# A change to a kernel

A Trainium2 kernel in Tile. Each change is traced through the code before it is run; then its result is given, and at the end why.

## The inputs

From the reference program:

~~~python
D_MODEL = 1024
BATCH = 1
SEQ = 256
DEPTH = 1
MIX_W = D_MODEL
HEAD_DIM = 64
ATTN_W = MIX_W // 2
N_ATTN_HEADS = ATTN_W // HEAD_DIM
N_KV_HEADS = 2
KV_W = N_KV_HEADS * HEAD_DIM
WINDOW = 128
BLOCK = 128
RET_W = MIX_W - ATTN_W
N_RET_HEADS = 4
RET_HEAD_DIM = RET_W // N_RET_HEADS
RET_CHUNK = 128
IN_W = ATTN_W + 2 * KV_W + 4 * RET_W
D_FF = 2816
CONV_WIDTH = 3
RMS_EPS = 1e-6
GN_EPS = 1e-6
MASK_VALUE = -1e30
CHUNK = 64
N_HEADS_A = 4
HEAD_DIM_A = 64
WIDTH_A = N_HEADS_A * 2 * HEAD_DIM_A
Q_BLOCK = 128
N_HEADS_B = 8
HEAD_DIM_B = 64
WIDTH_B = N_HEADS_B * HEAD_DIM_B
N_PREV_CHUNKS = 8
REL_CLIP = 128
IN_COLS = 3 * WIDTH_A + 3 * WIDTH_B + 2 * D_MODEL
N_EXPERTS = 32
TOP_K = 4
D_FF_2 = 1024
SWIGLU_ALPHA = 1.702
SWIGLU_LIMIT = 7.0
EXPERT_BLOCK = 128
DEEPNORM_ALPHA = (2 * DEPTH) ** 0.25
DEEPNORM_BETA = (8 * DEPTH) ** -0.25
LN_EPS = 1e-5
_drawn_inputs = setup_inputs
def setup_inputs(seed=0):
    out = dict(first_inputs(seed))
    for name, value in second_inputs(seed + 1).items():
        if name != "x":
            out[name + "_2"] = value
    return out
def setup_inputs(seed=0):
    import zlib
    import numpy as np
    out = dict(_drawn_inputs(seed))
    spreads = {}
    factors = {'mix_post_norm': 2.766,
     'ffn_pre_norm': 2.836,
     'conv_b': 5.997,
     'ffn_post_norm': 4.146,
     'b_gate_2': 8.0,
     'lambda_q1_2': 8.0,
     'lambda_k1_2': 8.0,
     'lambda_q2_2': 64.0,
     'lambda_k2_2': 52.688,
     'subln_w_2': 7.486,
     'rel_bias_2': 8.0,
     'w_branch_b_2': 2.949,
     'ln1_b_2': 2.677,
     'b_router_2': 19.418,
     'b_exp_in_2': 26.366,
     'b_exp_out_2': 8.0,
     'ln2_b_2': 2.85}
    for name, (base, spread) in spreads.items():
        noise = np.random.default_rng([zlib.crc32(name.encode()), seed]).standard_normal(out[name].shape)
        drawn = base * np.exp(spread * noise) if base else spread * noise
        out[name] = __import__('jax').numpy.asarray(drawn.astype(out[name].dtype))
    for name, factor in factors.items():
        out[name] = (out[name] * factor).astype(out[name].dtype)
    return out
~~~

## The kernel

This version passes the check below. Parts that the changes do not touch are left out, as marked.

~~~python
import math
from contextlib import ExitStack
import numpy as np
import concourse.bass as bass
import concourse.tile as tile
from concourse import mybir
F32 = mybir.dt.float32
F32R = mybir.dt.float32r
I32 = mybir.dt.int32
U32 = mybir.dt.uint32
AF = mybir.ActivationFunctionType
OP = mybir.AluOpType
AX = mybir.AxisListType
PSUM = bass.MemoryType.PSUM
ACT, DVE = mybir.EngineType.Activation, mybir.EngineType.DVE
D = 1024
S = 256
FF = 2816
NU = FF // 256
E = 32
# ... lines 21 to 27 stand in the diff
NPRE = 11 + 4 + 3 * NU + 20 + 4 + 4
ALPHA = 2.0 ** 0.25
LAM_INIT = 0.2
NEG = -1.0e30
C_MIXPRE, C_CONV, C_BGATE, C_SUBLN, C_LN1G, C_LN1B = 0, 8, 184, 200, 201, 209
NCOLV = 217
# ... lines 34 to 87 stand in the diff
                for c, n in ((0, 1024), (1024, 1024)) if i <= self.end - TAIL else ((0, 1024), (1024, 512), (1536, 512)):
# ... lines 89 to 103 stand in the diff
    return SLOTS[r // 2]
def build(nc, tc, ctx, a, dbg=None):
    V, A, T, G = nc.vector, nc.scalar, nc.tensor, nc.gpsimd
    def pool(stack, name, bufs=1, **kw):
        return stack.enter_context(tc.tile_pool(name=name, bufs=bufs, **kw))
    def show(name, ap):
        if dbg is not None and name in dbg:
# ... lines 111 to 130 stand in the diff
    V.memset(ones, 1.0)
    mhalf = keep.tile([128, 8], F32)
    V.memset(mhalf, -0.5)
    xp = ExitStack()
# ... lines 135 to 141 stand in the diff
        return tc.manual_schedule(engines={ACT, DVE})
    def after(*ins):
        stack = ExitStack()
        for x in ins:
            stack.enter_context(tc.issue_after(x.ins))
        return stack
    half = [slice(c, c + 512) for c in (0, 512)]
# ... lines 149 to 152 left out
    def mean_square(p, s, junk, eps, name):
        ss = p.tile([128, 1], F32, name=name + "s")
        A.activation(junk, s, AF.Square, accum_out=ss)
        V.tensor_scalar(ss, ss, 1.0 / D, eps, op0=OP.mult, op1=OP.add)
        return rsqrt(p, ss, 1, name)
    def split(src, hi, lo):
        return (A.activation(hi, src, AF.Copy),
                V.tensor_tensor(lo, src, hi.bitcast(F32), op=OP.subtract))
    def split_scaled(src, scale, hi, lo):
        return (A.activation(hi, src, AF.Copy, scale=scale),
                V.scalar_tensor_tensor(lo, src, scale, hi.bitcast(F32), op0=OP.mult, op1=OP.subtract))
    recent, turned, powed, squared = [None], [None], [None], [None]
    def to_feature_major(ps, src, hi, lo, k0, nk, scale=None, ts=(0, 1)):
        for t in ts:
            for k in range(k0, k0 + nk, 4):
# ... lines 168 to 171 left out
                if scale is None:
                    last = split(p, h, l)
                else:
                    last = split_scaled(p, scale, h, l)
        return last
    def proj_t(ps, w, xh, xl, nk=8, m0=0, nm=2, step=8):
        wh, wl = (x.rearrange("p (k c) -> p k c", k=nk) for x in w)
        p = ps.tile([128, nm, 256], F32, name="b")
        for k0 in range(0, nk, step):
            for i, (x, y) in enumerate(((wh, xh), (wh, xl), (wl, xh)) if step < 8 else ((wh, xh), (wl, xh), (wh, xl))):
                for m in range(nm):
                    c = slice((m0 + m) * 128, (m0 + m + 1) * 128)
# ... lines 184 to 192 left out
    def tile_n(p, w, xh, xl, t, c0=0, cols=256):
        wh, wl = (x.rearrange("p (k c) -> p k c", k=8) for x in w)
        r = slice(t * 128, (t + 1) * 128)
        for i, (x, y) in enumerate(((xh, wh), (xl, wh), (xh, wl))):
            for k in range(8):
                last = T.matmul(p[:, t, :], x[:, k, r], y[:, k, c0:c0 + cols], start=i == t == k == 0,
                                stop=i == 2 and k == 7, skip_group_check=True)
        return last
    def rows_n(acc, w, xh, xl, k0, first, last, ts=(0, 1)):
        wh, wl = (x.rearrange("p (k c) -> p k c", k=2) for x in w)
        order = [(kk, t) for kk in range(2) for t in ts]
        if last:
            order.sort(key=lambda o: o[1])
        for kk, t in order:
                r = slice(t * 128, (t + 1) * 128)
                for j, (x, y) in enumerate(((xh, wh), (xh, wl), (xl, wh))):
                    for n in range(2):
                        done = T.matmul(acc[t][n], x[:, k0 + kk, r], y[:, kk, n * 512:(n + 1) * 512],
                                        start=first and kk == 0 and j == 0, stop=last and kk == 1 and j == 2)
# ... lines 212 to 214 left out
    def bcast_row(p, r, name):
        t = p.tile([128, D], F32, name=name, bufs=1)
        nc.gpsimd.dma_start(t, a["rowv"][r:r + 1, :].to_broadcast([128, D]))
        return t
    def softmax_rows(p, s, nh, lo, n, sinks=None):
# ... lines 220 to 226 left out
        for h in range(nh):
            A.activation(s[:, h, lo:lo + n], s[:, h, lo:lo + n], AF.Exp, bias=nm[:, h:h + 1],
                         accum_out=sm[:, h:h + 1])
        if sinks is not None:
            es = p.tile([128, nh], F32, name="es")
            V.tensor_tensor(es, sinks, mx, op=OP.subtract)
            A.activation(es, es, AF.Exp)
# ... lines 234 to 237 left out
    def attention_pt(ps, p, pn, heads):
        pt = p.tile([128, len(heads), 384], F32, name="pt", bufs=2)
        for i, h in enumerate(heads):
# ... lines 241 to 244 left out
            (A.copy if i % 2 else V.tensor_copy)(pt[:, i, :], b)
        return pt
    pre = ExitStack()
    act = pool(pre, "act", 2, side="right")
# ... lines 249 to 251 left out
    def over_tokens(p, rs, name):
        b = ps.tile([128, 256], F32, name="b")
        for t, r in enumerate(rs):
            dg = p.tile([128, 128], F32, name="dg", bufs=2)
            V.tensor_scalar(dg, ident, r, None, op0=OP.mult)
            T.matmul(b[:, t * 128:(t + 1) * 128], ones, dg, start=True, stop=True)
        o = p.tile([128, 256], F32, name=name, bufs=1)
        A.copy(o, b)
        return o
    def over(x, n):
        return x[:, None, :].to_broadcast([128, n, 256])
    xh = act.tile([128, 8, 256], F32R, name="ah")
    xl = act.tile([128, 8, 256], F32R, name="al")
    xp4 = [ps.tile([128, 2, 256], F32, name="b") for _ in range(4)]
# ... lines 266 to 268 left out
    def upper(k):
# ... lines 270 to 272 left out
        else:
            A.activation(xh[:, k, :], src, AF.Copy, scale=f)
# ... lines 275 to 277 left out
    with tc.manual_schedule(engines={ACT, DVE, mybir.EngineType.Pool}):
        for c in range(2):
            for k in range(4 * c, 4 * c + 4):
                upper(k)
            ws.cut_in(1024 * c, 1024 * c + 512)
            for k in range(4 * c, 4 * c + 4):
                lower(k)
            start = ws.cut_in(1024 * c + 512, 1024 * c + 1024)
# ... lines 286 to 345 left out
        V.tensor_tensor(re, e, cb, op=OP.mult)
        V.tensor_tensor(t1, o, sb, op=OP.mult)
        V.tensor_tensor(re, re, t1, op=OP.subtract)
        V.tensor_tensor(ro, o, cb, op=OP.mult)
        t1 = w1.tile([128, 2, 256], F32, name="t1")
        V.tensor_tensor(t1, e, sb, op=OP.mult)
        V.tensor_tensor(ro, ro, t1, op=OP.add)
# ... lines 353 to 379 left out
    def decayed(h):
# ... lines 381 to 386 left out
        kq = w1.tile([128, 384], F32, name="kq", bufs=2)
        V.tensor_tensor(kq, b, decay[:, h, :], op=OP.mult)
        return kq
    def retained(h, kq):
# ... lines 391 to 395 left out
        A.copy(on[:, :, h, :], b)
# ... lines 397 to 418 left out
    for c in range(2):
        p = proj_n(ps, ws.next(), xh, xl)
        th = gr[:, :, c * 256:(c + 1) * 256]
        for t in range(2):
            A.activation(th[:, t, :], p[:, t, :], AF.Tanh, scale=hr[:, t:t + 1])
        V.scalar_tensor_tensor(th, th, 1.0, p, op0=OP.add, op1=OP.mult)
# ... lines 425 to 433 left out
    with after(recent[0]):
        rows_n(acc, ws.next(), mh, ml, 0, True, False)
    second = ws.next()
# ... lines 437 to 439 left out
    late = [ws.next(), ws.next()]
# ... lines 441 to 444 left out
    st2 = ExitStack()
    w2 = pool(st2, "w2", 2, side="right")
    row0, rowf = bcast_row(w2, 0, "ra"), bcast_row(w2, 9, "rb")
    xw = w2.tile([128, 2, D], F32, name="xw", bufs=1)
    for t in range(2):
        V.tensor_tensor(xw[:, t, :], xn[:, t, :], rowf, op=OP.mult)
    V.tensor_tensor(rowf, row0, rowf, op=OP.mult)
    def weighed(t, row, name):
        sq = w2.tile([128, D], mybir.dt.bfloat16, name="sq", bufs=1)
        tmp = w2.tile([128, D], F32, name="tmp", bufs=1)
        ss = w2.tile([128, 2], F32, name=f"{name}{t}s")
        for n in range(2):
            squared[0] = A.activation(sq[:, half[n]], acc[t][n], AF.Square, accum_out=ss[:, n:n + 1])
            V.tensor_tensor(tmp[:, half[1 - n]], acc[t][1 - n], row[:, half[1 - n]], op=OP.mult)
        V.tensor_scalar(ss[:, 0:1], ss[:, 0:1], 1.0 / D, 1e-6, op0=OP.mult, op1=OP.add)
        V.scalar_tensor_tensor(ss[:, 0:1], ss[:, 1:2], 1.0 / D, ss[:, 0:1], op0=OP.mult, op1=OP.add)
# ... lines 461 to 463 left out
    ws.split(1)
# ... lines 465 to 469 left out
    r1.append(r)
    summed(0, tmp)
    tmp, r = weighed(1, rowf, "r1")
    r1.append(r)
    for t in range(2):
        if t:
            summed(1, tmp)
        with after(squared[0]):
            ws.behind = to_feature_major(ps, lambda t, k: xw[:, t, k * 128:(k + 1) * 128], fh, fl, 0, 8, ts=(t,))
        ws.split(1 + t)
    rs = []
    for t in range(2):
        tmp = w2.tile([128, D], F32, name="tmp", bufs=1)
# ... lines 483 to 485 left out
        sq = w2.tile([128, D], mybir.dt.bfloat16, name="sq", bufs=1)
        rs.append(mean_square(w2, xn[:, t, :], sq, 1e-6, f"r2{t}"))
# ... lines 488 to 492 left out
        V.tensor_tensor(o, p, over(rt, 2), op=OP.mult)
        return o
    def conv(p, m, tile_i, out):
        c = C_CONV + 4 * tile_i
        A.activation(out[:, m, :], p[:, m, :], AF.Identity, scale=colv[:, c + 2:c + 3], bias=colv[:, c + 3:c + 4])
# ... lines 498 to 501 left out
    def down(i):
        yh, yl = ys.pop(i)
        rows_n(acc, ws.next(), yh, yl, 0, i == 0, i == NU - 1)
    for i in range(NU):
        pg = proj_t(ps, ws.next(), fh, fl, step=8 if i else 4)
        if i == 0:
            pv = proj_t(ps, ws.next(), fh, fl)
# ... lines 509 to 513 left out
        A.activation(cg, cg, AF.Gelu_apprx_tanh)
        pv = scaled(proj_t(ps, ws.next(), fh, fl) if i else pv)
# ... lines 516 to 518 left out
        V.tensor_tensor(cv, cv, cg, op=OP.mult)
        yh = w2.tile([128, 2, 256], F32R, name="yh", bufs=3)
        yl = w2.tile([128, 2, 256], F32R, name="yl", bufs=3)
        split(cv, yh, yl)
        ys[i] = yh, yl
        if i > 1:
            down(i - 2)
    with after(powed[0]):
        row1, lg, lb = bcast_row(w2, 1, "rc"), bcast_row(w2, 2, "ra"), bcast_row(w2, 3, "rb")
    hh = act.tile([128, 8, 256], F32R, name="ah")
# ... lines 529 to 535 stand in the diff
    wv = [ws.next(0), ws.next(0)]
    pv = [ps.tile([128, 2, 256], F32, name="b") for _ in wv]
    for t in range(2):
        for j in range(2):
            with after(*[back] if t else ()):
                back = rows_n(acc, late[j], *parts[j], 0, False, j == 1, (t,))
# ... lines 542 to 544 left out
        V.tensor_scalar(nmu, xs2[:, t:t + 1], -1.0 / D, None, op0=OP.mult)
        ve = w2.tile([128, 1], F32, name=f"lv{t}")
        sq = w2.tile([128, D], mybir.dt.bfloat16, name="sq", bufs=1)
        A.activation(sq, xn[:, t, :], AF.Square, bias=nmu, accum_out=ve)
        V.scalar_tensor_tensor(hg[:, t, :], xn[:, t, :], nmu, lg, op0=OP.add, op1=OP.mult)
        V.tensor_scalar(ve, ve, 1.0 / D, 1e-5, op0=OP.mult, op1=OP.add)
        lr = rsqrt(w2, ve, 1, f"lr{t}")
        V.scalar_tensor_tensor(xn[:, t, :], hg[:, t, :], lr, lb, op0=OP.mult, op1=OP.add)
        ws.behind = to_feature_major(ps, lambda t, k: xn[:, t, k * 128:(k + 1) * 128], hh, hl, 0, 8, ts=(t,))
        for p, w in zip(pv, wv):
            tile_n(p, w, hh, hl, t)
    close(st2)
# ... lines 557 to 563 stand in the diff
    w1 = pool(st4, "w4", side="right")
    lamt = w1.tile([128, 4, 64], F32, name="lamt")
    nc.gpsimd.dma_start(lamt.rearrange("p a b -> p (a b)"), a["small"][0:1, 8:264].to_broadcast([128, 256]))
    lp = w1.tile([128, 2, 64], F32, name="junk")
    ls = w1.tile([128, 2], F32, name="ls")
    V.tensor_tensor(lp, lamt[:, 0:4:2, :], lamt[:, 1:4:2, :], op=OP.mult)
    V.tensor_reduce(ls, lp, axis=AX.X, op=OP.add)
    with tc.issue_after(ws.behind[0].ins):
        A.activation(ls, ls, AF.Exp)
# ... lines 573 to 577 left out
    bg = w1.tile([128, 16], F32, name="bg")
    V.tensor_scalar(bg, colv[:, C_BGATE:C_BGATE + 16], 0.5, None, op0=OP.mult)
    def qk_t(name):
        o = w1.tile([128, 4, 256], F32, name=name)
        for c in range(2):
            p = proj_t(ps, ws.next(), hh, hl)
            A.copy(o[:, 2 * c:2 * c + 2, :], p)
        return o
    def v_n(o, c, p=None):
        V.tensor_copy(o[:, :, c * 256:(c + 1) * 256], p or proj_n(ps, ws.next(), hh, hl))
# ... lines 588 to 594 stand in the diff
    qA, kA = qk_t("q"), qk_t("k")
    sa = w1.tile([128, 8, 384], F32, name="sc")
    def alibi_tab(m, i):
        tb = w1.tile([128, 2, 256], F32, name="bias", bufs=3)
# ... lines 599 to 613 left out
    for g in range(2):
# ... lines 615 to 623 left out
        for t in range(2):
            for i in range(2):
                h = 2 * g + i
                junk = w1.tile([128, 128], F32, name="junk")
                A.activation(junk, b[:, t, i, :], AF.Square, accum_out=ssq[:, t * 4 + h:t * 4 + h + 1])
    def toep_tab(m, i):
        tb = w1.tile([128, 2, 256], F32, name="bias", bufs=3)
# ... lines 631 to 652 left out
    mo = pool(ctx, "mo")
    hn = mo.tile([128, 2, D], F32, name="hn")
# ... lines 655 to 670 left out
    over = mo.tile([E, E], I32, name="over")
    most = mo.tile([E, 1], I32, name="most")
    V.memset(gtok[:, :, :, 1], 0.0)
    for t in range(2):
        V.tensor_scalar(gtok[:, t, :, 1], gtok[:, t, :, 1], tok[:, t:t + 1], None, op0=OP.add)
# ... lines 676 to 683 stand in the diff
    br = rp.tile([128, E], F32, name="br")
    nc.gpsimd.dma_start(br, a["small"][0:1, 264:296].to_broadcast([128, E]))
    upper = rp.tile([128, 128], F32, name="upper")
    nc.gpsimd.dma_start(upper, a["tab"][:, T_U:T_U + 128])
    for k in range(8):
# ... lines 689 to 692 left out
    for c in range(2):
        wa, wb = ws.next(), ws.next()
        for mm in range(2):
            m = 4 * c + 2 * mm
# ... lines 697 to 710 stand in the diff
    for k in range(8):
        T.matmul(cs, ones, wrg[:, :, k, :], start=k == 0, stop=k == 7)
    cr = rp.tile([128, 2, E], F32, name="cr")
    V.tensor_copy(cr, cs)
    V.tensor_tensor(cr[:, 1, :], cr[:, 1, :], br, op=OP.add)
    acc = sums(pacc)
    for j in range(2):
        rows_n(acc, ws.next(), mgh, mgl, 2 * j, j == 0, False)
    late = [ws.next(), ws.next(2)]
# ... lines 720 to 722 left out
    junk = act.tile([128, D], F32, name="al")
# ... lines 724 to 728 left out
    def normed(t, *ins):
        for c in half:
            if t and not c.start:
                A.activation(hn[:, t, c], hn[:, t, c], AF.Copy, scale=lr[t])
                G.tensor_tensor(hn[:, t, c], hn[:, t, c], ln[:, 1, c], op=OP.add)
                continue
            with after(*ins):
                V.scalar_tensor_tensor(hn[:, t, c], hn[:, t, c], lr[t], ln[:, 1, c], op0=OP.mult, op1=OP.add)
    def chosen(t):
        V.scalar_tensor_tensor(logits[:, t, :], cr[:, 0, :], nmu[:, t:t + 1], raw[t], op0=OP.mult, op1=OP.add)
# ... lines 739 to 741 left out
        V.tensor_tensor(oneh[:, t], iota[:, None, 0:E].to_broadcast([128, K4, E]),
                        i8[:, t, 0:K4, None].to_broadcast([128, K4, E]), op=OP.is_equal)
        return V.tensor_reduce(sel[:, t, :], oneh[:, t].rearrange("p k e -> p e k"), axis=AX.X, op=OP.add)
    def one_hots(r0, pos):
        c = caps(r0)
        oh = mo.tile([128, 2, 2, 128 // c, c], F32, name="oneh")
        for t in range(2):
            for i in range(2):
                last = V.tensor_scalar(oh[:, t, i], iota[:, None, 1:c + 1].to_broadcast([128, 128 // c, c]),
                                       pos[:, t, r0 + i:r0 + i + 1], None, op0=OP.is_equal)
        return oh, last
    raw = []
    for t in range(2):
# ... lines 755 to 760 left out
        mean = V.tensor_scalar(nmu[:, t:t + 1], zs[:, t, 0:1], zs[:, t, 1:2], -1.0 / D, op0=OP.add, op1=OP.mult)
        for k0 in (0, 4):
# ... lines 763 to 767 left out
            else:
                copied = A.copy(zt[:, k0:k0 + 4, t * 128:(t + 1) * 128], p)
        ve = rp.tile([128, 1], F32, name=f"ve{t}")
        with after(*[copied] if t else ()):
            A.activation(junk, xn[:, t, :], AF.Square, bias=nmu[:, t:t + 1], accum_out=ve)
        V.tensor_scalar(ve, ve, 1.0 / D, 1e-5, op0=OP.mult, op1=OP.add)
        lr.append(rsqrt(rp, ve, 1, f"l1{t}"))
# ... lines 775 to 777 left out
        raw.append(b)
        V.scalar_tensor_tensor(hn[:, t, :], xn[:, t, :], nmu[:, t:t + 1], ln[:, 0, :], op0=OP.add, op1=OP.mult)
# ... lines 780 to 782 left out
    last = chosen(1)
# ... lines 784 to 789 left out
    normed(1, last)
# ... lines 791 to 796 left out
    with after(done):
        V.tensor_tensor(ex, v8[:, :, 0:K4], v8[:, :, 0:1].to_broadcast([128, 2, K4]), op=OP.subtract)
    A.activation(ex, ex, AF.Exp)
    sm = rp.tile([128, 2], F32, name="sme")
    V.tensor_reduce(sm, ex, axis=AX.X, op=OP.add)
    V.reciprocal(sm, sm)
    V.tensor_tensor(ex, ex, sm[:, :, None].to_broadcast([128, 2, K4]), op=OP.mult)
    V.tensor_tensor(oneh.rearrange("p t k e -> p (t k) e"), oneh.rearrange("p t k e -> p (t k) e"),
                    ex.rearrange("p t k -> p (t k)")[:, :, None].to_broadcast([128, 8, E]), op=OP.mult)
# ... lines 806 to 811 left out
    em = pool(ctx, "em", 4, space=PSUM)
    macc = pool(ctx, "macc", 1, space=PSUM)
    acc = sums(macc)
    scr = [acc[t][n] for t in range(2) for n in range(2)]
    def sort_experts():
        sp = mo
        b = scr[0][:, 0:2 * E].rearrange("p (i e) -> p i e", i=2)
        for i, (x, y) in enumerate(((sel, ones), (ones, sel))):
            for t in range(2):
                T.matmul(b[0:E, i, :], x[:, t, :] if i == 0 else x[:, 0:E], y[:, 0:E] if i == 0 else y[:, t, :],
# ... lines 822 to 832 stand in the diff
                        op=OP.is_gt)
        b = scr[1][:, 0:2]
        T.matmul(b, key[:, 2:6, :].rearrange("p a e -> p (a e)"), ones[0:E, 0:2], start=True, stop=True)
        rank = sp.tile([128, 1], F32, name="rank")
        V.tensor_copy(rank, b[:, 0:1])
        perm = sp.tile([128, 4 * E], F32, name="perm")
        V.tensor_scalar(perm, places, rank, None, op0=OP.is_equal)
        V.tensor_copy(key[:, 6, :], sortc[:, 1:2].to_broadcast([E, E]))
        b = scr[2][0:E, 0:2 * E].rearrange("p (i e) -> p i e", i=2)
        T.matmul(b[:, 0, :], key[:, 6, :], perm[0:E, 0:E], start=True, stop=True)
# ... lines 843 to 845 left out
        V.tensor_scalar(over, cn, 0.0, None, op0=OP.max)
        V.tensor_reduce(most, over, axis=AX.X, op=OP.max)
        b = scr[3][:, 0:128]
        T.transpose(b, pg.rearrange("p j t e -> p (j t e)"), ident)
        pgt = ep.tile([128, 128], F32, name="pgt", bufs=1)
# ... lines 851 to 864 left out
        bw = ep.tile([128, D], F32, name="xs", bufs=3)
        for t in range(2):
            nc.gpsimd.dma_start(bw[64 + t * E:64 + (t + 1) * E, :], a["bout"])
        for n in range(2):
            for t in range(2):
                r = slice(64 + t * E, 64 + (t + 1) * E)
                T.matmul(acc[t][n], pgt[r, :], bw[r, n * 512:(n + 1) * 512], start=False, stop=False,
                         skip_group_check=True)
        for t in range(2):
            yield
# ... lines 875 to 883 stand in the diff
        c = caps(r0)
        oh, _ = first if r0 == 0 else one_hots(r0, posm)
        xs = [ep.tile([128, 8, c], F32, name="xs", bufs=3) for _ in range(2)]
        for i in range(2):
            slots_of[r0 + i] = [xs[i]]
        per = min(8, 256 // c)
        for at, k0 in enumerate(range(0, 8, per)):
            b = (em.tile([128, 512], F32, name="m") if r0 else scr[at])[:, 0:per * 2 * c]
            b = b.rearrange("p (k i c) -> p k i c", k=per, i=2)
            for kk in range(per):
                f = slice((k0 + kk) * 128, (k0 + kk + 1) * 128)
                for t in range(2):
                    T.matmul(b[:, kk], hn[:, t, f], oh[:, t, :, 0, :], start=t == 0, stop=t == 1)
            for i in range(2):
                (A.copy if i else V.tensor_copy)(xs[i][:, k0:k0 + per], b[:, :, i, :])
            yield
        for i in range(2):
# ... lines 901 to 904 left out
            gs = ep.tile([128, 2], F32, name="gs", bufs=5)
            V.tensor_copy(gs, b)
            V.tensor_scalar(gs[:, 0:1], gs[:, 0:1], 0.5, None, op0=OP.mult)
            so = ep.tile([128, 256], F32R, name="so", bufs=3)
            V.tensor_scalar(so, iota[:, 0:S], gs[:, 1:2], None, op0=OP.is_equal)
            slots_of[r0 + i] += gs[:, 0:1], so
    def hidden(xs, c):
        n = 128 // c
        b = em.tile([128, 512], F32, name="m")
        for kh in range(2):
            w = ws.next().rearrange("p (k c) -> p k c", k=4)
# ... lines 916 to 920 left out
        h = ep.tile([128, 512], F32, name="hs")
        A.copy(h, b)
        return h
    def gated(r, f, h, c):
# ... lines 925 to 931 left out
        gu = ep.tile([128, 2, 2, c], F32, name="gu", bufs=1)
        both = gu.rearrange("p j i c -> p (j i) c")
        V.tensor_tensor(both, p[:, :, 0:c], bexp[:, r, f].rearrange("p j i -> p (j i)")[:, :, None].to_broadcast([128, 4, c]),
# ... lines 935 to 938 left out
        V.tensor_scalar(gs, gs, 7.0, None, op0=OP.min)
        th = ep.tile([128, 2, c], F32, name="th")
        A.activation(th, gs, AF.Tanh, scale=0.851)
        V.tensor_scalar(us, us, 8.0, -6.0, op0=OP.min, op1=OP.max)
        V.scalar_tensor_tensor(th, th, 1.0, gs, op0=OP.add, op1=OP.mult)
        ac = ep.tile([128, 2, c], F32, name="ea", bufs=4)
        V.tensor_tensor(ac, us, th, op=OP.mult)
        return ac
    def out_rows(ys, j, ac, c):
        w = ws.next().rearrange("p (k c) -> p k c", k=2)
        for n in range(2):
            for kk in range(2):
                g = (0, kk, 2 * ((n + j) % 2) + kk)[(128, 64, 32).index(c)]
                T.matmul(ys[n][g * c:(g + 1) * c], ac[:, kk, :], w[:, kk, n * 512:(n + 1) * 512],
# ... lines 953 to 960 stand in the diff
    def scatter(yh, yl, so, first, last):
        for t in range(2):
            for y in (yh, yl):
                for n in range(2):
                    T.matmul(acc[t][n], so[:, t * 128:(t + 1) * 128], y[:, n, :], start=first and y is yh,
                             stop=last and y is yl, skip_group_check=True)
    slots_of = {}
    todo = gather(0)
    for _ in range(4):
# ... lines 970 to 972 left out
    for r in range(E):
# ... lines 974 to 981 left out
        for f in range(1, 4):
            h2 = hidden(xs, c)
            us.append(gated(r, f - 1, h, c))
# ... lines 985 to 988 left out
        ys = [em.tile([128, 512], F32, name="m") for _ in range(2)]
        if r == E - 1:
            us.append(gated(r, 3, h, c))
        for f in range(4):
            out_rows(ys, f, us[f], c)
            if f == 0 and r < E - 1:
                us.append(gated(r, 3, h, c))
            next(todo, None)
        _, gate, so = slots_of.pop(r)
# ... lines 998 to 1000 left out
    n = nc.values_load(most[0:1, 0:1], min_val=0, max_val=S)
# ... lines 1002 to 1004 left out
    e1 = pool(ctx, "e1", 1)
    rows = ws.next()
    z = e1.tile([128, 2, D], F32, name="z")
    stat = e1.tile([128, 8], F32, name="stat")
    st = e1.tile([128, 2, 6], F32, name="st")
    mv = e1.tile([128, 2], F32, name="mv")
    rr = e1.tile([128, 2], F32, name="rr")
    def out(t, n):
        nc.sync.dma_start(a["out"][t * 128:(t + 1) * 128, half[n]], z[:, t, half[n]])
    with tc.manual_schedule(engines={ACT, DVE, mybir.EngineType.Pool}):
        junk = [z[:, 1, half[n]] for n in range(2)]
        for n in range(2):
            A.activation(junk[n], acc[1][n], AF.Identity, accum_out=stat[:, n:n + 1])
# ... lines 1018 to 1021 left out
        V.tensor_scalar(stat[:, 5:6], stat[:, 0:1], stat[:, 1:2], -1.0 / D, op0=OP.add, op1=OP.mult)
        for n in range(2):
            A.activation(junk[n], acc[1][n], AF.Square, bias=stat[:, 5:6], accum_out=stat[:, 2 + n:3 + n])
        for n in range(2):
            V.scalar_tensor_tensor(z[:, 0, half[n]], acc[0][n], mv[:, 0:1], rows[:, half[n]], op0=OP.subtract, op1=OP.mult)
        for n in range(2):
            V.scalar_tensor_tensor(z[:, 0, half[n]], z[:, 0, half[n]], rr[:, 0:1], rows[:, D + n * 512:D + (n + 1) * 512],
                                   op0=OP.mult, op1=OP.add)
            out(0, n)
            if n == 0:
                V.tensor_scalar(stat[:, 6:7], stat[:, 2:3], stat[:, 3:4], 1.0 / D, op0=OP.add, op1=OP.mult)
# ... lines 1033 to 1035 left out
        A.activation(z[:, 1, half[1]], acc[1][1], AF.Identity, scale=rr[:, 1:2], bias=stat[:, 7:8])
        V.scalar_tensor_tensor(z[:, 1, half[0]], acc[1][0], stat[:, 5:6], rows[:, half[0]], op0=OP.add, op1=OP.mult)
        V.scalar_tensor_tensor(z[:, 1, half[0]], z[:, 1, half[0]], rr[:, 1:2], rows[:, D:D + 512], op0=OP.mult, op1=OP.add)
        out(1, 0)
        V.tensor_tensor(z[:, 1, half[1]], z[:, 1, half[1]], rows[:, half[1]], op=OP.mult)
        V.tensor_tensor(z[:, 1, half[1]], z[:, 1, half[1]], rows[:, D + 512:], op=OP.add)
        out(1, 1)
def overflow(ctx, nc, tc, ps, a, acc, hn, iota, ident, posm, gtok, bexp, ids, over):
    V, A, T = nc.vector, nc.scalar, nc.tensor
    p = ctx.enter_context(tc.tile_pool(name="ov", bufs=1))
# ... lines 1046 to 1048 left out
    nc.sync.dma_start(cap, a["sortc"][0:1, 2 + E:2 + 2 * E].to_broadcast([128, E]))
    with tc.For_i(0, E, 1) as r:
        V.tensor_scalar(num, num, 1.0, None, op0=OP.add)
        n = nc.values_load(over[0:1, bass.ds(r, 1)], min_val=0, max_val=S)
# ... lines 1053 to 1056 left out
def block(nc, p, ps, a, acc, hn, iota, ident, posm, gtok, bexp, ids, num, cap, r, past):
    V, A, T = nc.vector, nc.scalar, nc.tensor
    e = nc.sync.value_load(ids[0:1, bass.ds(r, 1)], min_val=0, max_val=E - 1)
    base = p.tile([128, 1], F32, name="base")
    one = p.tile([128, E], F32, name="one")
    V.tensor_scalar(one, iota[:, 0:E], num, None, op0=OP.is_equal)
    mine = p.tile([128, 2, 3], F32, name="mine")
    pick = p.tile([128, E], F32, name="pick")
    V.tensor_tensor(pick, cap, one, op=OP.mult)
    V.tensor_reduce(base, pick, axis=AX.X, op=OP.add)
    V.tensor_scalar(base, base, float(past), None, op0=OP.add)
    oh = p.tile([128, 2, 128], F32, name="oh")
    for t in range(2):
        for i, src in enumerate((gtok[:, t, :, 0], gtok[:, t, :, 1], posm[:, t, :])):
            V.tensor_tensor(pick, src, one, op=OP.mult)
# ... lines 1072 to 1074 left out
    bias = p.tile([128, 16], F32, name="bias")
    for c in range(16):
        V.tensor_tensor(pick, bexp[:, :, c % 8 // 2, c // 8, c % 2], one, op=OP.mult)
        V.tensor_reduce(bias[:, c:c + 1], pick, axis=AX.X, op=OP.add)
    xs = p.tile([128, 8, 128], F32, name="xs")
    for k in range(8):
        b = ps.tile([128, 128], F32, name="m")
        c = slice(k * 128, (k + 1) * 128)
        for t in range(2):
            T.matmul(b, hn[:, t, c], oh[:, t, :], start=t == 0, stop=t == 1)
        A.copy(xs[:, k, :], b)
# ... lines 1086 to 1092 left out
    V.tensor_scalar(st, iota[:, 0:S], gs[:, 1:2], gs[:, 0:1], op0=OP.is_equal, op1=OP.mult)
    at = p.tile([128, 8, 128], F32, name="at")
    us = p.tile([128, 128], F32, name="us")
    th = p.tile([128, 128], F32, name="th")
# ... lines 1097 to 1103 stand in the diff
        for kh in range(2):
            w = weights(2 * f + kh).rearrange("p (k c) -> p k c", k=4)
            for kk in range(4):
                k = 4 * kh + kk
                T.matmul(b, xs[:, k, :], w[:, kk, :], start=k == 0, stop=k == 7)
        A.copy(hs, b)
# ... lines 1110 to 1112 left out
        for i in range(2):
            c = 2 * f + i
            g = at[:, c, :]
            V.tensor_scalar(g, b[:, i, :], bias[:, c:c + 1], 7.0, op0=OP.add, op1=OP.min)
            V.tensor_scalar(us, b[:, 2 + i, :], bias[:, 8 + c:9 + c], 8.0, op0=OP.add, op1=OP.min)
            A.activation(th, g, AF.Tanh, scale=0.851)
            V.scalar_tensor_tensor(g, th, 1.0, g, op0=OP.add, op1=OP.mult)
            V.scalar_tensor_tensor(g, us, -6.0, g, op0=OP.max, op1=OP.mult)
    y = [ps.tile([128, 512], F32, name="m") for _ in range(2)]
# ... lines 1122 to 1128 left out
    for n in range(2):
        A.copy(ys[:, n, :], y[n])
# ... lines 1131 to 1134 left out
def _cols(w, cols):
    k = w.shape[0] // 128
    c = 2048 // k
    w = w[:, cols].reshape(k, 128, -1, c)
    return np.ascontiguousarray(w.transpose(2, 1, 0, 3)).reshape(-1, 128, 2048)
def _rows(w):
    return np.ascontiguousarray(w.reshape(-1, 2, 128, 1024).transpose(0, 2, 1, 3)).reshape(-1, 128, 2048)
def _tables():
# ... lines 1143 to 1150 left out
    arg = (np.arange(256, dtype=f)[None, :] * angle[:, None]).astype(f).astype(np.float64)
# ... lines 1152 to 1154 left out
    for h in range(4):
# ... lines 1156 to 1158 left out
        d = np.concatenate([d0, d1], 1).astype(np.float64)
# ... lines 1160 to 1163 left out
    rel = np.concatenate([off, diag], 1)
# ... lines 1165 to 1170 left out
def _sortc():
    e = np.arange(E)
    k = np.where(e < FIXED, 1000000 * (FIXED - e), E - 1 - e)
    row = np.concatenate([k, [caps(r) for r in range(E)]])
    return np.concatenate([k[:, None], e[:, None], np.tile(row, (E, 1))], 1).astype(np.float32)
def _places():
    order = list(range(FIXED)) + sorted(range(FIXED, E), key=lambda r: -caps(r))
# ... lines 1178 to 1180 left out
    return rank.reshape(4 * E, 4 * E)
def _layout(i):
    w_in = i["w_in"][0]
    ar = np.arange
    qa = np.concatenate([ar(h * 64, h * 64 + 64) for m in range(4) for h in (m, m + 4)])
    ev = np.concatenate([ar(h * 128, h * 128 + 128, 2) for h in range(4)])
    cols = np.concatenate([qa, ar(512, 768), 768 + ev, 769 + ev, 1280 + ev, 1281 + ev, ar(1792, 2816)])
    wi = _cols(w_in, cols)
    wo = _rows(i["w_out"][0][np.concatenate([qa, ar(512, 1024)])])
    up = _cols(i["w_up"][0], ar(2 * FF))
    dn = _rows(i["w_down"][0])
    wi2 = _cols(i["w_in_2"][0], np.concatenate([ar(1024, 1536), ar(1024), ar(1536, 5120)]))
    ba, bb = (_cols(i[n][0], ar(1024)) for n in ("w_branch_a_2", "w_branch_b_2"))
    wo2 = _rows(i["w_out_2"][0])
    parts = [wi, wo]
    for u in range(NU):
        parts += [up[u:u + 1], up[NU + u:NU + u + 1]]
        if u > 1:
            parts.append(dn[u - 2:u - 1])
# ... lines 1200 to 1209 stand in the diff
        i["b_gate_2"].reshape(-1, 128), i["subln_w_2"].reshape(-1, 128),
        i["ln1_g_2"].reshape(-1, 128), i["ln1_b_2"].reshape(-1, 128)])
    rowv = np.concatenate([i[n].reshape(1, -1) for n in (
        "mix_post_norm", "ffn_post_norm", "ln_in_g_2", "ln_in_b_2", "ln1_g_2", "ln1_b_2", "ln2_g_2", "ln2_b_2",
        "mix_pre_norm", "ffn_pre_norm")])
    small = np.concatenate([
        i["attn_sinks"][0][[0, 4, 1, 5, 2, 6, 3, 7]], i["lambda_q1_2"][0], i["lambda_k1_2"][0],
        i["lambda_q2_2"][0], i["lambda_k2_2"][0], i["b_router_2"][0]]).reshape(1, -1)
# ... lines 1218 to 1220 left out
    return {
        "x": i["x"][0], "wpre": wpre, "wexp": wexp, "colv": colv.T, "bin": i["b_exp_in_2"][0].reshape(E, 2, 4, 2, 128).transpose(2, 0, 1, 3, 4).reshape(4 * E, 512),
        "bfix": i["b_exp_in_2"][0][:FIXED].reshape(FIXED, 2, 4, 2, 128).transpose(4, 0, 2, 1, 3).reshape(128, -1),
        "fold": np.tile(np.eye(32, dtype=np.float32), (4, 1)), "sortc": _sortc(), "places": _places(),
        "rowv": rowv, "small": small, "toep": toep,
        "wr": i["w_router_2"][0].reshape(8, 128, E).transpose(1, 0, 2).reshape(128, -1), "bout": i["b_exp_out_2"][0],
        "tab": _tables(), "tokid": (ar(2)[None, :] * 128 + p).astype(np.float32),
    }
def _program(shapes, debug=None):
# ... lines 1230 to 1232 left out
    a["out"] = nc.dram_tensor("out_0_dram", (S, D), F32, kind="ExternalOutput").ap()
    dbg = {n: nc.dram_tensor(n, s, F32, kind="ExternalOutput").ap() for n, s in (debug or {}).items()}
    with tile.TileContext(nc, schedule_with_timeline_sim=True) as tc, ExitStack() as ctx:
        build(nc, tc, ctx, a, dbg)
    return nc
def kernel(**inputs):
    from concourse.bass_utils import run_bass_kernel_spmd
    arrays = {n: np.ascontiguousarray(v) for n, v in _layout({k: np.asarray(v) for k, v in inputs.items()}).items()}
    nc = _program({n: v.shape for n, v in arrays.items()})
    r = run_bass_kernel_spmd(nc, [{f"in_{n}_dram": v for n, v in arrays.items()}], core_ids=[0])
    return r.results[0]["out_0_dram"].reshape(1, S, D)
~~~

## The check

Each version is built for the chip and then run in the instruction-level simulator with its race detector on. The run must end, and the outputs must be finite and agree with the reference within bounds. A version can fail by a data race, a semaphore race, a deadlock, NaN or inf, wrong values, a read of memory that it has not written, or a refusal by the build. The simulator fills memory that was never written with NaN and refuses most reads of bytes that still belong to an earlier tile. Tile gives a tile its slot at its first write; tiles of one tag take their slots in the order in which the code first writes them, while other ready work may be reordered; a deadlock over slots is found when the kernel is built.

## Change 1, to the kernel above

~~~diff
--- before.py
+++ after.py
@@ -21,7 +21,7 @@
 K4 = 4
 FIXED = 2
 SLOTS = (64, 32, 32, 128, 32, 32, 128, 32, 32, 64, 64, 64, 64, 64, 64, 32)
-RING = 10
+RING = 3
 HALVES = 3
 TAIL = 7
 SORT = ((0, 2), (0, 3), (3, 1), (18, 1), (20, 1))
@@ -34,54 +34,50 @@
 T_ID, T_U, T_IOTA, T_COS, T_SIN, T_DEC, T_SLIDE, T_ALIBI = 0, 128, 256, 520, 776, 1032, 2568, 2824
 NTAB = 3848
 class Stream:
-    def __init__(self, tc, ring, halves, slots, look=1):
-        self.tc, self.nc, self.halves, self.slots = tc, tc.nc, halves, [s for s, _ in slots]
-        self.plain = [n for _, n in slots]
-        self.spare, self.free = ring[0], ring[1:]
+    def __init__(self, tc, ring, halves, slots, cut, look=1):
+        self.tc, self.nc, self.free, self.halves, self.slots = tc, tc.nc, ring, halves, slots
         self.raw, self.loaded, self.used, self.cut = {}, 0, 0, 0
         self.held, self.parts = [], {}
         self.look = look
         self.behind, self.extra = (), []
-        self.end = max(i for i, n in enumerate(self.plain) if not n)
-        self.last = len(slots) - 2
+        self.end = cut - 1
     @staticmethod
     def tile(slot, dtype):
-        return slot[0].tile([128, 2048], dtype, name=slot[1], tag=slot[1])
+        return slot[0].tile([128, 4096], dtype, name=slot[1], tag=slot[1])
     def ahead(self, most=1000):
         while self.loaded < len(self.slots) and most and self.free:
             slot = self.free.pop(0)
+            t = self.tile(slot, F32)
             s = self.slots[self.loaded]
-            t = self.tile(slot, F32)
             s = s() if callable(s) else s
-            size = 2048 if 0 < self.loaded < self.last else 1024
-            for c in range(0, 2048, size):
-                c = slice(c, c + size)
-                self.nc.sync.dma_start(t[:, c], s[:, c])
-            self.raw[self.loaded] = t, slot
+            size = 4096 if 0 < self.loaded < len(self.slots) - 2 else 1024
+            for c in range(0, s.shape[-1], size):
+                self.nc.sync.dma_start(t[:, c:c + size], s[:, c:c + size])
+            for i in range(2):
+                self.raw[2 * self.loaded + i] = t[:, i * 2048:(i + 1) * 2048], slot
             self.loaded += 1
             most -= 1
     def cut_in(self, c0, c1):
         t, slot = self.raw[0]
         if c0 == 0:
-            self.parts[0] = self.tile(self.halves[0], F32R), self.tile(self.spare, F32R)
+            b = self.tile(self.halves[0], F32R)
+            self.parts[0] = b[:, 0:2048], b[:, 2048:]
             self.cut = 1
         h, l = (x[:, c0:c1] for x in self.parts[0])
         done = self.nc.scalar.activation(h, t[:, c0:c1], AF.Copy)
         self.nc.gpsimd.tensor_tensor(l, t[:, c0:c1], h.bitcast(F32), op=OP.subtract)
-        if c1 == 2048:
-            self.raw[0], self.spare = (None, self.spare), slot
         return done
     def split(self, most):
-        for i in range(self.used, self.used + most):
-            if i not in self.raw or i in self.parts or self.plain[i]:
+        for i in range(self.used, min(self.used + most, self.end + 1)):
+            if i not in self.raw or i in self.parts:
                 continue
             t, slot = self.raw[i]
             if self.extra:
-                h = self.tile(self.extra.pop(), F32R)
+                h, l = (q.tile([128, 2048], F32R, name=n, tag=n) for q, n in self.extra.pop())
             else:
-                h = self.tile(self.halves[self.cut % len(self.halves)], F32R)
+                b = self.tile(self.halves[self.cut % len(self.halves)], F32R)
+                h, l = b[:, 0:2048], b[:, 2048:]
                 self.cut += 1
-            l = self.tile(self.spare, F32R)
             with ExitStack() as order:
                 for b in self.behind:
                     order.enter_context(self.tc.issue_after(b.ins))
@@ -89,15 +85,19 @@
                     c = slice(c, c + n)
                     self.nc.scalar.activation(h[:, c], t[:, c], AF.Copy)
                     self.nc.vector.tensor_tensor(l[:, c], t[:, c], h[:, c].bitcast(F32), op=OP.subtract)
-            self.parts[i], self.raw[i] = (h, l), (None, self.spare)
-            self.spare = slot
+            self.parts[i] = h, l
+            if i % 2:
+                self.free.append(slot)
     def next(self, ahead=None):
         if len(self.held) > 1:
-            self.free.append(self.held.pop(0))
+            i, slot = self.held.pop(0)
+            if i % 2:
+                self.free.append(slot)
         self.ahead()
         self.split(1 + (self.look if ahead is None else ahead))
         t, slot = self.raw.pop(self.used)
-        self.held.append(slot)
+        if self.used > self.end:
+            self.held.append((self.used, slot))
         self.used += 1
         return self.parts.pop(self.used - 1, t)
 def caps(r):
@@ -111,20 +111,21 @@
             nc.sync.dma_start(dbg[name], ap)
     keep = pool(ctx, "keep")
     ring = pool(ctx, "ring")
-    halves = pool(ctx, "halves", HALVES)
+    halves = pool(ctx, "halves")
+    single = pool(ctx, "single")
     regs = {}
     def part(r, i):
         if r < FIXED:
-            return a["wexp"][12 * r + i]
+            return a["wexp"][6 * r + i]
         def later():
             if r not in regs:
                 regs[r] = nc.sync.value_load(ids[0:1, r:r + 1], min_val=0, max_val=E - 1)
-            return a["wexp"][bass.ds(regs[r] * 12 + i, 1)].rearrange("o p c -> (o p) c")
+            return a["wexp"][bass.ds(regs[r] * 6 + i, 1)].rearrange("o p c -> (o p) c")
         return later
-    slots = [(a["wpre"][i], False) for i in range(NPRE)]
-    slots += [(part(r, i), True) for r in range(E) for i in range(12)]
-    slots.append((a["rowv"][6:8, :].rearrange("r d -> (r d)")[None, :].to_broadcast([128, 2 * D]), True))
-    ws = Stream(tc, [(ring, f"w{i}") for i in range(RING)], [(halves, "wh")] * HALVES, slots)
+    slots = [a["wpre"][i] for i in range(NPRE // 2)]
+    slots += [part(r, i) for r in range(E) for i in range(6)]
+    slots.append(a["rowv"][6:8, :].rearrange("r d -> (r d)")[None, :].to_broadcast([128, 2 * D]))
+    ws = Stream(tc, [(ring, f"w{i}") for i in range(RING)], [(halves, f"wh{i}") for i in range(HALVES)], slots, NPRE)
     ident = keep.tile([128, 128], F32)
     colv = keep.tile([128, NCOLV], F32)
     ones = keep.tile([128, 128], F32)
@@ -135,7 +136,7 @@
     xn = pool(xp, "xp", side="right").tile([128, 2, D], F32, name="xn")
     for t in range(2):
         nc.sync.dma_start(xn[:, t, :], a["x"][t * 128:(t + 1) * 128, :])
-    ws.ahead(2)
+    ws.ahead(1)
     nc.scalar.dma_start(ident, a["tab"][:, T_ID:T_ID + 128])
     nc.scalar.dma_start(colv, a["colv"])
     def in_order():
@@ -529,7 +530,7 @@
     hl = act.tile([128, 8, 256], F32R, name="al")
     xs2 = w2.tile([128, 2], F32, name="xs2")
     hg = w2.tile([128, 2, D], F32, name="xw", bufs=1)
-    ws.extra.append((pool(st2, "more", side="right"), "wh"))
+    ws.extra.append(((pool(st2, "more", side="right"), "wh"), (single, "one")))
     late = [ws.next(), ws.next()]
     parts = [ys.pop(i) for i in (NU - 2, NU - 1)]
     ws.split(2)
@@ -557,7 +558,7 @@
     show("h", xn)
     st3 = ExitStack()
     ring2 = pool(ctx, "ring2")
-    gt = [ring2.tile([128, 8, 256], F32, name=f"w{RING + i}") for i in range(2)]
+    gt = ring2.tile([128, 2, 8, 256], F32, name="w")
     oh = act.tile([128, 8, 256], F32R, name="ah")
     ol = act.tile([128, 8, 256], F32R, name="al")
     st4 = ExitStack()
@@ -588,7 +589,7 @@
     def gates(i):
         p = proj_t(ps, ws.next(), hh, hl)
         for m in range(2):
-            A.activation(gt[i // 4][:, 2 * i % 8 + m, :], p[:, m, :], AF.Tanh, scale=0.5, bias=bg[:, 2 * i + m:2 * i + m + 1])
+            A.activation(gt[:, i // 4, 2 * i % 8 + m, :], p[:, m, :], AF.Tanh, scale=0.5, bias=bg[:, 2 * i + m:2 * i + m + 1])
     vA, vB = (w1.tile([128, 2, 512], F32, name=n) for n in ("va", "vb"))
     for c in range(2):
         v_n(vA, c, pv[c])
@@ -676,8 +677,8 @@
     aid = mo.tile([128, 128], F32, name="aid")
     V.tensor_scalar(aid, ident, ALPHA, None, op0=OP.mult)
     ring3 = pool(ctx, "ring3")
-    ws.halves = ws.halves + [(ring3, f"w{RING + 3}")]
-    mab = ring3.tile([128, 2, 2, 2, 256], F32, name=f"w{RING + 2}")
+    ws.halves = ws.halves + [(ring3, "w")]
+    mab = single.tile([128, 2, 2, 2, 256], F32, name="one")
     rp = pool(st3, "rp", side="right")
     wrg = rp.tile([128, 2, 8, E], F32, name="wrg")
     nc.gpsimd.dma_start(wrg[:, 0].rearrange("p k e -> p (k e)"), a["wr"])
@@ -697,14 +698,14 @@
             pa = proj_t(ps, wa, oh, ol, nk=4, m0=2 * mm)
             pb = proj_t(ps, wb, oh[:, 4:8, :], ol[:, 4:8, :], nk=4, m0=2 * mm)
             ma, mb = mab[:, mm, 0], mab[:, mm, 1]
-            V.scalar_tensor_tensor(ma, gt[0][:, m:m + 2, :], 1.0, pa, op0=OP.add, op1=OP.mult)
-            V.scalar_tensor_tensor(mb, gt[1][:, m:m + 2, :], 1.0, pb, op0=OP.add, op1=OP.mult)
+            V.scalar_tensor_tensor(ma, gt[:, 0, m:m + 2, :], 1.0, pa, op0=OP.add, op1=OP.mult)
+            V.scalar_tensor_tensor(mb, gt[:, 1, m:m + 2, :], 1.0, pb, op0=OP.add, op1=OP.mult)
             V.tensor_tensor(ma, ma, mb, op=OP.add)
             A.activation(mgh[:, m:m + 2, :], ma, AF.Copy, scale=0.5)
             V.scalar_tensor_tensor(mgl[:, m:m + 2, :], ma, 0.5, mgh[:, m:m + 2, :].bitcast(F32),
                                    op0=OP.mult, op1=OP.subtract)
-    ln = ring2.tile([128, 2, D], F32, name=f"w{RING + 1}")
-    ws.free += [(ring2, f"w{RING}"), (ring3, f"w{RING + 2}")]
+    ln = single.tile([128, 2, D], F32, name="one")
+    ws.free.append((ring2, "w"))
     for i in range(2):
         nc.gpsimd.dma_start(ln[:, i, :], a["rowv"][4 + i:5 + i, :].to_broadcast([128, D]))
     cs = ps.tile([128, 2, E], F32, name="b")
@@ -822,11 +823,11 @@
                          start=t == 0, stop=t == 1)
         cn = sp.tile([E, E], F32, name="cn")
         V.tensor_copy(cn, b[0:E, 0, :])
-        places = ep.tile([128, 128], F32, name="yl", bufs=1)
+        places = ep.tile([128, 128], F32, name="places", bufs=1)
         nc.gpsimd.dma_start(places, a["places"])
         bw = ep.tile([128, 512], F32, name="xs", bufs=3)
         nc.gpsimd.dma_start(bw, a["bin"])
-        key = ep.tile([E, 7, E], F32, name="yh", bufs=1)
+        key = ep.tile([E, 7, E], F32, name="key", bufs=1)
         V.tensor_scalar(key[:, 0, :], b[0:E, 0, :], float(E), sortc[:, 0:1], op0=OP.mult, op1=OP.add)
         V.scalar_tensor_tensor(key[:, 1, :], b[0:E, 1, :], float(E), sortc[:, 2:2 + E], op0=OP.mult, op1=OP.add)
         V.tensor_tensor(key[:, 2:6, :], key[:, 0:1, :].to_broadcast([E, 4, E]), key[:, 1:2, :].to_broadcast([E, 4, E]),
@@ -875,9 +876,7 @@
             for n in range(2):
                 T.matmul(acc[t][n], aid, hn[:, t, n * 512:(n + 1) * 512], start=False, stop=False,
                          skip_group_check=True)
-    ws.free += [(ring2, f"w{RING + 1}"), (ring3, f"w{RING + 3}"), ws.spare] + [(halves, "wh")] * HALVES
-    more = pool(ctx, "more4")
-    ws.free += [(more, f"w{i}") for i in range(2)]
+    ws.free += ws.halves + [(pool(ctx, "more4"), "w")]
     ex2 = ExitStack()
     ep = pool(ex2, "ep", 2)
     def gather(r0):
@@ -953,8 +952,8 @@
                          start=(j == kk == 0) if c == 128 else j < 64 // c, stop=j == 3 and (kk == 1 or c < 128) or c == 32 and j == 2,
                          skip_group_check=True)
     def weigh(ys, gate):
-        yh = ep.tile([128, 2, 512], F32R, name="yh", bufs=1)
-        yl = ep.tile([128, 2, 512], F32R, name="yl", bufs=1)
+        y = single.tile([128, 2, 2, 512], F32R, name="one")
+        yh, yl = y[:, 0], y[:, 1]
         for n in range(2):
             split_scaled(ys[n], gate, yh[:, n, :], yl[:, n, :])
         return yh, yl
@@ -1097,7 +1096,7 @@
     hs = p.tile([128, 512], F32, name="hs")
     def weights(i):
         w = p.tile([128, 2048], F32, name="w", bufs=2)
-        nc.sync.dma_start(w, a["wexp"][bass.ds(e * 12 + i, 1)].rearrange("o p c -> (o p) c"))
+        nc.sync.dma_start(w, a["wexp"][bass.ds(e * 6 + i // 2, 1)].rearrange("o p c -> (o p) c")[:, i % 2 * 2048:(i % 2 + 1) * 2048])
         return w
     for f in range(4):
         b = ps.tile([128, 512], F32, name="m")
@@ -1200,10 +1199,10 @@
     parts.append(dn[NU - 2:])
     parts += [wi2, ba[0:1], bb[0:1], ba[1:2], bb[1:2], wo2]
     wpre = np.concatenate(parts)
-    assert wpre.shape[0] == NPRE
+    assert wpre.shape[0] == NPRE and NPRE % 2 == 0
     e1 = i["w_exp_in_2"][0].reshape(E, 2, 4, 128, 2, 4, 256).transpose(0, 5, 1, 3, 2, 4, 6).reshape(E, 8, 128, 2048)
     e2 = i["w_exp_out_2"][0].reshape(E, 4, 2, 128, 1024).transpose(0, 1, 3, 2, 4).reshape(E, 4, 128, 2048)
-    wexp = np.concatenate([e1, e2], 1).reshape(12 * E, 128, 2048)
+    wpre, wexp = (w.reshape(-1, 2, 128, 2048).transpose(0, 2, 1, 3).reshape(-1, 128, 4096) for w in (wpre, np.concatenate([e1, e2], 1)))
     conv = np.concatenate([i["conv_w"][0], i["conv_b"]]).reshape(4, 44, 128).transpose(1, 0, 2).reshape(-1, 128)
     colv = np.concatenate([
         i["mix_pre_norm"].reshape(-1, 128), conv,
~~~

### Trace

1. The diff, in order.
- `RING` goes from 10 to 3.
- `Stream` uses [128, 4096] slots holding two parts each. The `spare` swap is gone, and `halves` tiles hold h and l side by side. `split` frees a slot after its odd part, and `held` tracks only parts above `end`.
- Pools: `halves` gets tags `wh0..wh2`, and a new pool `single` has tag `one`.
- `slots` holds pairs, and the expert index becomes `6 * r + i`.
- `ws.ahead(1)` replaces `ws.ahead(2)`.
- `extra` carries two (pool, tag) entries.
- `gt` is one tile. `mab`, `ln` and the y tile of `weigh` move to tag `one`.
- `places` and `key` get their own tags.
- The `ws.free` additions change, and so do the overflow weight index and the host layout.

2. Space per partition. `ring`+`halves`: before 10×8 + 3×8 = 104 KiB; now 3×16 + 3×16 + `single` 8 = 104 KiB. `ring2` is 16 KiB before and after (2·8·256·4). `ring3` was two 8 KiB tags and is now one 16 KiB tag. `more4` is 16 KiB both ways. `ep` loses `yh`/`yl` (8 KiB) and gains `places` (512 B) and `key` (896 B). Nothing grows.

3. Host layout. `NPRE` = 11+4+33+20+4+4 = 76, which is even, giving 38 pairs. `reshape(-1, 2, 128, 2048).transpose(0, 2, 1, 3)` puts part 2j in columns 0–2047 and part 2j+1 in 2048–4095. `raw[2 * loaded + i]` slices the same way. Experts have 12 parts, hence 6 pairs. The overflow path reads `e * 6 + i // 2` and columns `i % 2 * 2048`, at most row 31·6+5 = 191 of 192. These agree.

4. The final rows. Parts total 76+384 = 460, so the row slot is pair 230 and `raw[460]` is its first half. Its source is 2048 wide, and the load loop runs to `s.shape[-1]`, so columns 2048–4095 stay unwritten. Is part 461 ever read? The last `ws.next()` is `rows`, which reads at most column 2047. It closes.

5. Ring progress, first trips. `ahead(1)` loads pair 0. The first `next` loads pairs 1 and 2, then `split(2)` skips 0 (already in `parts`) and splits 1, which frees slot 0. The next call loads pair 3 and splits 2; the one after splits 3 and frees slot 1. `raw` therefore always contains the part wanted. The DMA into a freed slot waits for the old tile's readers, the split instructions, which come earlier in the code. No cycle.

6. Ring progress, experts. Only parts from 76 on enter `held`. At used = 78 part 76 is popped, which is even, so nothing is freed; at 79 part 77 frees its slot. Slots available by then: 3 ring + `ring2` + 4 halves + `more4` = 9, so pairs 38–46 load. Pair 50, the first to call `value_load` on `ids`, is appended at about used = 85; the old code reached part 100 at about 83. The dynamic load is not moved earlier.

7. Half rotation. `halves` was one tag with three buffers, and is now three fixed tags chosen by `cut % len`. With three entries the order is the same. `cut_in` leaves `cut` = 1, so part p uses cut p until `extra`. At used = 45 part 46 is split, cut becoming 47. The first `late` call splits 47 into `extra`, leaving cut 47. Part 48 takes wh2 (formerly 44), 49 takes wh0 (45), 50 takes wh1 (46). All those consumers are emitted before.

8. Rotation after `ws.halves + [(ring3, "w")]`. Taking look as 1, parts through 68 are split, so 67 sits in wh0, 68 in wh1, and cut = 68. Then 69 takes 68 % 4 = 0, wh0, whose part 67 is consumed. Part 70 takes 69 % 4 = 1, wh1, which is part 68, `wa`. The split of 70 is emitted inside the second `ws.next()` of `wa, wb = ws.next(), ws.next()`, before the matmuls that read `wa`. Is this a deadlock or an overwrite?

9. The split of 70 waits for the release of `wa`'s tile, and that release depends on every reader, later ones included, so nothing is overwritten. For a cycle, a `wa` matmul would have to need the split of 70. It needs wh1's earlier contents, `oh`/`ol`, and PSUM tiles emptied by lines written before the split; the two `scalar_tensor_tensor` lines only read the results. The loop stands at the function's outer level, outside any `manual_schedule` block, so those DVE lines are ready work that may pass the blocked split. The next write into wh1 is part 74, later in code order. The cost is a stall only.

10. The rest of the tail: 71 in wh2 (66), 72 in `ring3`, 73 in wh0 (69), 74 in wh1 (70), 75 in wh2 (71). Each predecessor's matmuls are emitted before the `next` that splits. This closes, though left-out lines may change `look`.

11. Tag `one`. Its tiles in order: l of part 47, `mab`, `ln`, then one y per expert. Part 47 is consumed in the `late` loop, before `mab` is written. `mab` is last read by the `mgl` line, before the `ln` DMAs. `ln` is last read in `normed(1, last)`, before any `weigh`. Each y is read by `scatter`, with one buffer as `yh`/`yl` had. Every size is 8 KiB.

12. `gt[:, 0, m:m + 2, :]` is [128, 2, 256], as before. Its last read precedes `ws.free.append((ring2, "w"))`. The four halves enter `ws.free` after the matmuls of 72–75. `y[:, 0]` is [128, 2, 512] F32R, which `split_scaled` and `scatter` take unchanged. ACT writes h and DVE writes l in disjoint columns of one tile.

13. GpSimd in `cut_in` works on SBUF only, which suits the Trainium skill's PSUM page: GpSimd has no PSUM access. DMA sources and destinations keep dim 0 as the partition.

14. Forecast: the riskiest new access is part 70's write into wh1 while `wa` is unread. It is closed by the release waiting on all readers and by the loop's free ordering. No certain fault remains; a slot cycle in the tail is the residual risk. The version is expected to pass.

Verdict before the run: it passes the check (chance of passing: 77 in 100).

### Result

The version passed the check. It also gave the right result on a Trainium2 chip.

## Why change 1 passed

A near version was refused by the build:

~~~text
ValueError: Not enough space for pool "more" with 16 kb per partition, max_allocated=0 in MemoryType.SB. There was 8.75 kb per partition left
  Pool allocated at kernel.py:108
  line 1240, in kernel: nc = _program({n: v.shape for n, v in arrays.items()})
  line 1234, in _program: with tile.TileContext(nc, schedule_with_timeline_sim=True) as tc, ExitStack() as ctx:
~~~

From that version to this one:

~~~diff
--- before.py
+++ after.py
@@ -74,9 +74,9 @@
             t, slot = self.raw[i]
             if self.extra:
-                b = self.tile(self.extra.pop(), F32R)
+                h, l = (q.tile([128, 2048], F32R, name=n, tag=n) for q, n in self.extra.pop())
             else:
                 b = self.tile(self.halves[self.cut % len(self.halves)], F32R)
+                h, l = b[:, 0:2048], b[:, 2048:]
                 self.cut += 1
-            h, l = b[:, 0:2048], b[:, 2048:]
             with ExitStack() as order:
                 for b in self.behind:
@@ -531,5 +531,5 @@
     xs2 = w2.tile([128, 2], F32, name="xs2")
     hg = w2.tile([128, 2, D], F32, name="xw", bufs=1)
-    ws.extra.append((pool(st2, "more", side="right"), "wh"))
+    ws.extra.append(((pool(st2, "more", side="right"), "wh"), (single, "one")))
     late = [ws.next(), ws.next()]
     parts = [ys.pop(i) for i in (NU - 2, NU - 1)]
~~~

The deciding place is the space at pool `more`, opened while `w2` is live. The deciding rule comes from the message: a pool must fit in what is left of each partition. The near version cut part 47 into one [128, 4096] F32R tile there: 4096 × 4 B = 16 KiB against 8.75 KiB left, 7.25 KiB short. That build gave no program.

Here `for q, n in self.extra.pop()` makes two [128, 2048] tiles of 8 KiB. The h tile goes to `more`, with 0.75 KiB to spare. The l tile goes to `(single, "one")`, which `mab`, `ln` and the `weigh` tile need anyway at 8 KiB each. Their first writes follow part 47 in code order, and part 47 is consumed by `rows_n(acc, late[j], ...)` before `mab` is written, so the one buffer is free in time.

The rest of the budget moves without growth: `ring` and `halves` held 80 + 24 = 104 KiB; now 48 + 48 plus 8 for `single` is again 104. The old kernel also kept `more` at 8 KiB, with l in `spare`. The half rotation, where with `look` at 1 the split of part 70 into the buffer of part 68 stands in the code before the matmuls that read `wa`, built and ran without a deadlock.

The trace in hindsight. The forecast was right. Steps 2 and 11 carry it: 104 KiB on both sides, and tag `one` handed from part 47 to `mab`, `ln` and y in turn. Step 2 lists no line for `more`, the pool with 0.75 KiB of margin, and step 14 names part 70 as riskiest instead; the narrow place was not seen, though the unchanged total does cover it. Steps 8 and 10 rest on `look` staying 1, which left-out lines could alter; step 11 on unprinted reads of `ln`; step 9 on the scheduler passing blocked work. The pass settles the doubt about a slot cycle in the tail; it does not measure the stall that step 9 predicts.

To carry over. When two buffers are merged into one wider tile, check every short-lived pool that used to hold just one of them, with the other live pools counted in, and check that any borrowed one-buffer tag is consumed before its next writer.
